# A change to a kernel

A Trainium2 kernel in Tile. Each change is traced through the code before it is run; then its result is given, and at the end why.

## The inputs

From the reference program:

~~~python
D_MODEL = 2048
BATCH = 1
SEQ = 512
DEPTH = 1
DEC_BATCH = 8
DEC_SEQ = 4
PAST_LEN = 4096
PAGE_SIZE = 128
MIX_WIDTH = D_MODEL
ATTN_WIDTH = MIX_WIDTH // 2
POOL_WIDTH = MIX_WIDTH - ATTN_WIDTH
HEAD_DIM = 64
N_HEADS_A = ATTN_WIDTH // HEAD_DIM
DILATED_CONFIGS = ((128, 1), (512, 4), (2048, 16))
MAX_WINDOW = max(w for w, _ in DILATED_CONFIGS)
BLOCK = 128
POOL_WINDOWS = (2, 4, 8, 16)
N_POOL_GROUPS = len(POOL_WINDOWS)
POOL_GROUP_DIM = POOL_WIDTH // N_POOL_GROUPS
POOL_STATE = max(POOL_WINDOWS) - 1
NUM_BUCKETS = 32
MAX_DISTANCE = MAX_WINDOW
D_FF = -(-8 * D_MODEL // (3 * 256)) * 256
IN_COLS = 3 * ATTN_WIDTH + POOL_WIDTH
EPS = 1e-6
kernel_name = "hymba_dilated_pool_decoder_step"
_drawn_inputs = setup_inputs
def setup_inputs(seed: int = 0) -> dict:
    key = jax.random.key(seed)
    ks = jax.random.split(key, 16)
    win_cache = min(MAX_WINDOW, PAST_LEN)
    nrm = jax.random.normal
    f32 = jnp.float32
    return {
        "x_prompt": nrm(ks[0], (BATCH, SEQ, D_MODEL), f32),
        "x_sample": nrm(ks[1], (DEC_BATCH, DEC_SEQ, D_MODEL), f32),
        "cache_k": nrm(ks[2], (DEPTH, DEC_BATCH, win_cache, N_HEADS_A, HEAD_DIM), f32),
        "cache_v": nrm(ks[3], (DEPTH, DEC_BATCH, win_cache, N_HEADS_A, HEAD_DIM), f32),
        "state_pool": nrm(ks[4], (DEPTH, DEC_BATCH, POOL_STATE, POOL_WIDTH), f32),
        "rel_bias": 0.5 * nrm(ks[5], (NUM_BUCKETS, N_HEADS_A), f32),
        "norm_mix": 1.0 + 0.05 * nrm(ks[6], (DEPTH, D_MODEL), f32),
        "w_in": nrm(ks[7], (DEPTH, D_MODEL, IN_COLS), f32) * D_MODEL ** -0.5,
        "w_pool": nrm(ks[8], (DEPTH, N_POOL_GROUPS, POOL_GROUP_DIM, POOL_GROUP_DIM), f32) * POOL_GROUP_DIM ** -0.5,
        "pool_scale": 1.0 + 0.05 * nrm(ks[9], (DEPTH, POOL_WIDTH), f32),
        "w_out": nrm(ks[10], (DEPTH, MIX_WIDTH, D_MODEL), f32) * MIX_WIDTH ** -0.5,
        "norm_ffn": 1.0 + 0.05 * nrm(ks[11], (DEPTH, D_MODEL), f32),
        "w_gate": nrm(ks[12], (DEPTH, D_MODEL, D_FF), f32) * D_MODEL ** -0.5,
        "w_up": nrm(ks[13], (DEPTH, D_MODEL, D_FF), f32) * D_MODEL ** -0.5,
        "w_down": nrm(ks[14], (DEPTH, D_FF, D_MODEL), f32) * D_FF ** -0.5,
        "norm_final": 1.0 + 0.05 * nrm(ks[15], (D_MODEL,), f32),
    }
def setup_inputs(seed=0):
    import zlib
    import numpy as np
    out = dict(_drawn_inputs(seed))
    spreads = {}
    factors = {}
    for name, (base, spread) in spreads.items():
        noise = np.random.default_rng([zlib.crc32(name.encode()), seed]).standard_normal(out[name].shape)
        drawn = base * np.exp(spread * noise) if base else spread * noise
        out[name] = __import__('jax').numpy.asarray(drawn.astype(out[name].dtype))
    for name, factor in factors.items():
        out[name] = (out[name] * factor).astype(out[name].dtype)
    return out
~~~

## The kernel

This version passes the check below. Parts that the changes do not touch are left out, as marked.

~~~python
import math
from collections import deque
from contextlib import ExitStack
import numpy as np
import concourse.bass as bass
import concourse.tile as tile
from concourse import mybir
F32 = mybir.dt.float32
F32R = mybir.dt.float32r
AF = mybir.ActivationFunctionType
ALU = mybir.AluOpType
AX = mybir.AxisListType
PSUM = bass.MemoryType.PSUM
DRAM = bass.MemoryType.DRAM
P = 128
DM = 2048
KT = DM // P
SEQ = 512
DB, DT = 8, 4
NS = DB * DT
TOK = SEQ + NS
HALF = TOK // 2
H, DH = 16, 64
FF = 5632
NFF = FF // P
NB = 32
WC = 2048
EPS = 1e-6
NEG = -1.0e30
CONFIGS = ((128, 1), (512, 4), (2048, 16))
POOL_W = (2, 4, 8, 16)
PST = 15
KEYS = [i for i in range(WC - 512) if i % 16 < DT] + list(range(WC - 512, WC))
NK = len(KEYS)
NJ = NK // P
NL = NK + NS
HL = NL // 2
NK1 = HL - NS
PIECE = 2048
U_ORDER = [6, 7, 4, 5, 2, 3, 0, 1]
CHUNK = 11
def bucket(d):
    if d < NB // 2:
        return max(d, 0)
    v = np.log(np.float32(d) / np.float32(NB // 2)) / np.float32(math.log(WC / (NB // 2))) * np.float32(NB // 2)
    return min(NB // 2 + int(v), NB - 1)
def mult(d):
    return sum(1 for w, s in CONFIGS if 0 <= d <= w and d % s == 0)
def split12(x):
    m, e = np.frexp(np.float64(x))
    hi = np.ldexp(np.round(m * 4096) / 4096, e)
    return np.float32(hi), np.float32(np.float64(x) - hi)
def constants():
    c = {}
# ... lines 55 to 87 left out
    c["sel"] = sel
    c["delta"] = (r[:, None] // NB == np.arange(DT)[None]).astype(np.float32)
    vm = (rb[:, None, None] % 4 == np.arange(4)[None, :, None]) & (rl[:, None, None] == np.arange(P)[None, None] // 64)
    c["vmask"] = vm.astype(np.float32)
    c["sel64"] = ((rh * 32 + rb * 4 + rt)[:, None] == np.arange(64)[None]).astype(np.float32)
    c["rcnt"] = np.ascontiguousarray(np.broadcast_to(1.0 / np.arange(1, 17, dtype=np.float32), (P, 16)))
    c["ident"] = np.eye(P, dtype=np.float32)
    return c
class Stream:
    def __init__(self, nc, pool, units, width, ahead_dma, ahead_prep, held):
        self.nc, self.pool, self.units, self.width = nc, pool, units, width
        self.ahead_dma, self.ahead_prep, self.held = ahead_dma, ahead_prep, held
        self.nd = self.np = self.nu = 0
        self.raw, self.parts = {}, {}
    def load(self, upto):
        while self.nd < min(len(self.units), upto):
            ap = self.units[self.nd]
            t = self.pool.tile([P, self.width, P], F32, tag="raw", name="raw", bufs=self.ahead_dma)
            self.nc.sync.dma_start(t[:, :ap.shape[1]], ap)
            self.raw[self.nd] = (t, ap.shape[1])
            self.nd += 1
    def prep(self, upto):
        nc = self.nc
        bufs = self.ahead_prep + self.held
        while self.np < min(len(self.units), upto):
            self.load(self.np + 1)
            t, n = self.raw.pop(self.np)
            hi = self.pool.tile([P, self.width, P], F32R, tag="whi", name="whi", bufs=bufs)
            lo = self.pool.tile([P, self.width, P], F32R, tag="wlo", name="wlo", bufs=bufs)
            nc.scalar.activation(hi[:, :n], t[:, :n], AF.Copy)
            nc.vector.tensor_sub(lo[:, :n], t[:, :n], hi[:, :n].bitcast(F32))
            self.parts[self.np] = (hi, lo, n)
            self.np += 1
    def next(self):
        self.prep(self.nu + 1 + self.ahead_prep)
        self.load(self.np + self.ahead_dma)
        r = self.parts.pop(self.nu)
        self.nu += 1
        return r
def program(ctx, tc, a):
    nc = tc.nc
    ctx.enter_context(tc.manual_schedule())
    def pool(name, side="left", **k):
        return tc.tile_pool(name=name, bufs=1, side=side, **k)
    cst = ctx.enter_context(pool("cst"))
    dr = ctx.enter_context(tc.tile_pool(name="dr", bufs=1, space=DRAM))
    pacc = ctx.enter_context(tc.tile_pool(name="pacc", bufs=1, space=PSUM))
    dma = nc.sync.dma_start
    gains = cst.tile([P, 3, KT], F32, name="gains")
    nc.scalar.dma_start(gains, a["gains"])
    ones = cst.tile([P, P], F32, name="ones")
    nc.gpsimd.memset(ones, 1.0 / DM)
    fd = dr.tile([H, P, 640], F32, name="fd")
    mixd = [dr.tile([P, TOK], F32, name=f"mixd{i}") for i in range(KT)]
    x1d = [dr.tile([P, TOK], F32, name=f"x1d{i}") for i in range(KT)]
    def two(t):
        return t.rearrange("p (a b) -> p a b", a=2)
    def acc_tile():
        return pacc.tile([P, 2, 512], F32, tag="acc", name="acc", bufs=2)
    def mm3(acc, wh, wl, xh, xl, i, kt, start, stop):
        for h in range(2):
            c = slice(h * HALF, (h + 1) * HALF)
            o = acc[:, h, :HALF]
            nc.tensor.matmul(o, wh[:, i, :], xh[:, kt, c], start=start, stop=False)
            nc.tensor.matmul(o, wh[:, i, :], xl[:, kt, c], start=False, stop=False)
            nc.tensor.matmul(o, wl[:, i, :], xh[:, kt, c], start=False, stop=stop)
    def inv_rms(pool, ssum, banks, out):
        v = pool.tile([P, TOK], F32, name="rv", tag="rv")
        s = pool.tile([P, TOK], F32, name="rs", tag="rs")
        for h in range(2):
            c = slice(h * HALF, (h + 1) * HALF)
            nc.tensor.matmul(banks[h][:, :HALF], ones, ssum[:, c], start=True, stop=True)
            nc.vector.tensor_scalar(v[:, c], banks[h][:, :HALF], EPS, None, op0=ALU.add)
        nc.scalar.activation(s, v, AF.Sqrt)
        nc.vector.reciprocal(out, s)
# ... lines 163 to 166 left out
    UW = 4
    NU = KT // UW
# ... lines 169 to 172 left out
    order += [24 + ft for ft in u_order]
    col = lambda w, nt, u: w[nt][:, UW * u:UW * u + UW, :]
    units = []
    for u in range(NU):
        units += [col(a["w_in"], nt, u) for nt in order[:2]]
    for nt in order[2:]:
        units += [col(a["w_in"], nt, u) for u in range(NU)]
    for i in range(KT // 2):
        for nt in (i, i + KT // 2):
            units += [col(a["w_out"], nt, u) for u in range(NU)]
    chunks = [(c, min(CHUNK, NFF - c)) for c in range(0, NFF, CHUNK)]
    pa = ExitStack()
    wpa = ctx.enter_context(pool("wpa"))
    ws = Stream(nc, wpa, units, UW, 4, 3, 2)
    hp_ = pa.enter_context(pool("hp"))
    hH = hp_.tile([P, KT, TOK], F32R, name="hH")
    hL = hp_.tile([P, KT, TOK], F32R, name="hL")
    rinv = hp_.tile([P, TOK], F32, name="rinv")
    ep = pa.enter_context(pool("ep"))
    psx = ExitStack()
    pS = psx.enter_context(tc.tile_pool(name="pS", bufs=1, space=PSUM))
    accq, acck = acc_tile(), acc_tile()
    with pool("st", side="right") as sp:
        rb33 = sp.tile([NB + 1, H], F32, name="rb33")
        nc.gpsimd.memset(rb33, 1.0)
        nc.scalar.dma_start(rb33[:NB], a["rel_bias"])
        c33 = sp.tile([NB + 1, 640], F32, name="c33")
        nc.scalar.dma_start(c33, a["c33"])
        f_sb = ep.tile([H, 640], F32, name="f_sb", tag="pm")
        fps = pS.tile([P, 2, 512], F32, tag="samp", name="fps")
        for i in range(2):
            nc.tensor.matmul(fps[:H, i, :320], rb33, c33[:, 320 * i:320 * i + 320], start=True, stop=True)
        ssum = sp.tile([P, TOK], F32, name="ssum")
        xts = [None] * KT
        def load_x(lo, hi):
            for kt in range(lo, hi):
                xts[kt] = sp.tile([P, TOK], F32, name="xt", tag="xt", bufs=KT)
                dma(xts[kt], a["xT"][kt])
        def norm_step(kt):
            x = xts[kt]
            gcol = gains[:, 0, kt:kt + 1]
            nc.scalar.activation(hH[:, kt, :], x, AF.Copy, scale=gcol)
            nc.vector.scalar_tensor_tensor(hL[:, kt, :], x, gcol, hH[:, kt, :].bitcast(F32), op0=ALU.mult,
                                           op1=ALU.subtract)
        def square_step(kt):
            if kt == 0:
                nc.scalar.activation(ssum, xts[kt], AF.Square)
            else:
                sq = sp.tile([P, TOK], F32, name="sq", tag="sq", bufs=2)
                nc.scalar.activation(sq, xts[kt], AF.Square)
                nc.vector.tensor_add(ssum, ssum, sq)
        load_x(0, 1)
        ws.load(2)
        load_x(1, 4)
        ws.load(4)
        load_x(4, 8)
        ws.load(5)
        load_x(8, KT)
        nc.vector.tensor_copy(f_sb.rearrange("p (a b) -> p a b", a=2), fps[:H, :, :320])
        norm_step(0)
        ws.prep(2)
        norm_step(1)
        for u in range(NU):
            wq, wk = ws.next(), ws.next()
            for i in range(UW):
                kt = UW * u + i
                if kt + 2 < KT:
                    norm_step(kt + 2)
                square_step(kt)
                for acc, w in ((accq, wq), (acck, wk)):
                    mm3(acc, w[0], w[1], hH, hL, i, kt, kt == 0, kt == KT - 1)
        dma(fd, f_sb[:, None, :].to_broadcast([H, P, 640]))
        inv_rms(sp, ssum, [pS.tile([P, 512], F32, tag=t, name="racc") for t in "ST"], rinv)
    ra = ExitStack()
    at = ra.enter_context(pool("at", side="right"))
    pieces = []
    for g in range(4):
        for kh in range(2):
            for bl in range(4):
                pieces.append((a["ck0"] if kh == 0 else a["ck1"])[g, bl])
        for j in range(NJ):
            pieces.append(a["cv"][g, j])
    NBUF = 3
    loaded = deque()
    state = {"n": 0}
    ident = at.tile([P, P], F32, name="ident")
    rb4 = at.tile([P, H], F32, name="rb4")
    delta = at.tile([P, DT], F32, name="delta")
    bohR = at.tile([P, NL], F32R, name="bohR")
    browR = at.tile([16, NL], F32R, name="browR")
    selR = at.tile([16, P], F32R, name="selR")
    vmask = at.tile([P, 4, P], F32, name="vmask")
    sel64 = at.tile([P, 64], F32, name="sel64")
    btH = at.tile([P, 4, P], F32R, name="btH")
    btL = at.tile([P, 4, P], F32R, name="btL")
    qz = [at.tile([P, 2, 160], F32, name=f"qz{i}") for i in range(4)]
    qd = [at.tile([P, 2, 32], F32, name=f"qd{i}") for i in range(4)]
    kn = [at.tile([P, NS], F32, name=f"kn{i}") for i in range(4)]
    vn = [at.tile([P, P], F32, name=f"vn{i}") for i in range(4)]
    pt7 = at.tile([P, P], F32, name="pt7")
    kvp = [None]
    def load_piece():
        n = state["n"]
        if n < len(pieces):
            src = pieces[n]
            t = kvp[0].tile([P, PIECE], F32, tag="kv", name="kv", bufs=NBUF)
            w = src.shape[1] * src.shape[2]
            v = t[:, :w].rearrange("p (c k) -> p c k", c=src.shape[1])
            dma(v, src)
            loaded.append(v)
            state["n"] = n + 1
    def setup_steps():
        for t in qz + qd + vn + [pt7]:
            nc.gpsimd.memset(t, 0.0)
        with pool("tmp", side="right") as tmp:
# ... lines 288 to 291 left out
            boh = tmp.tile([P, NL], F32, name="boh")
            dma(boh, a["boh"])
            brow = tmp.tile([16, NL], F32, name="brow")
            dma(brow, a["brow"])
            sel = tmp.tile([16, P], F32, name="sel")
# ... lines 297 to 300 left out
            rbH = tmp.tile([P, H], F32R, name="rbH")
            rbL = tmp.tile([P, H], F32R, name="rbL")
            nc.scalar.activation(rbH, rb4, AF.Copy)
            nc.vector.tensor_sub(rbL, rb4, rbH.bitcast(F32))
            nc.scalar.activation(bohR, boh, AF.Copy)
            nc.scalar.activation(browR, brow, AF.Copy)
            nc.scalar.activation(selR, sel, AF.Copy)
            yield
            for src, dst in ((rbH, btH), (rbL, btL)):
                for g in range(4):
                    for hpl in range(2):
                        for hl in range(2):
                            h = 4 * g + 2 * hpl + hl
                            o = dst[:, g, hpl * 64:hpl * 64 + 64].rearrange("p (b l t) -> p b l t", b=DB, l=2)[:, :, hl]
                            nc.vector.tensor_scalar(o, delta[:, None, :].to_broadcast([P, DB, DT]),
                                                    src[:, h:h + 1].bitcast(F32), None, op0=ALU.mult)
                    if g % 2:
                        yield
        kvp[0] = ra.enter_context(pool("kvp", side="right"))
        for _ in range(NBUF):
            load_piece()
        yield
    qT, kT, vT, spl = {}, {}, {}, {}
    def q_out(hp, acc):
        qT[hp] = ep.tile([P, TOK], F32, name="qT", tag="tA")
        nc.vector.scalar_tensor_tensor(two(qT[hp]), acc[:, :, :HALF], DH ** -0.5, two(rinv), op0=ALU.mult, op1=ALU.mult)
    def k_out(hp, acc):
        kT[hp] = ep.tile([P, TOK], F32, name="kT", tag="tB")
        nc.vector.tensor_mul(two(kT[hp]), acc[:, :, :HALF], two(rinv))
        dma(a["k"][hp], kT[hp])
    def v_out(hp, acc):
        vT[hp] = at.tile([P, TOK], F32, name="vT", tag="vT", bufs=2)
        nc.vector.tensor_mul(two(vT[hp]), acc[:, :, :HALF], two(rinv))
        dma(a["v"][hp], vT[hp])
    def spread(hp):
# ... lines 336 to 346 left out
        for n, s in (("q", q), ("k", k)):
            hi = at.tile([P, SEQ], F32R, name=n + "h", tag=n + "h")
            lo = at.tile([P, SEQ], F32R, name=n + "l", tag=n + "l")
# ... lines 350 to 353 left out
    def prompt_steps(hp):
# ... lines 355 to 357 left out
        for s in range(2):
            t = at.tile([P, SEQ], F32, name="th", tag=f"th{s}")
            dma(t, bass.AP(tensor=fd.tensor, offset=fd.offset + (2 * hp + s) * P * 640 + 127, ap=[[639, P], [1, SEQ]]))
            th.append(t)
        pt = pS.tile([P, 4, P], F32, tag="T", name="tps")
        for j in range(4):
            nc.tensor.transpose(pt[:, j], v[:, j * P:(j + 1) * P], ident)
        vtok = at.tile([P, 4, P], F32, name="vtok", tag="vtok")
        nc.vector.tensor_copy(vtok, pt)
        yield
        pt = pS.tile([P, 4, P], F32, tag="T", name="tps")
# ... lines 369 to 371 left out
        ptt = [at.tile([P, 3, SEQ], F32, name="ptt", tag=f"ptt{s}") for s in range(2)]
        probs, sms = {}, {}
        def scores(n):
# ... lines 375 to 378 left out
            ps = pS.tile([P, 512], F32, tag="S", name="S")
# ... lines 380 to 383 left out
            prob = at.tile([P, SEQ], F32, name="prob", tag="prob", bufs=3)
            sm = at.tile([P, 4], F32, name="sm", tag="sm", bufs=4)
# ... lines 386 to 390 left out
        def scaled(n):
            w = (n // 2 + 1) * P
            sm = sms.pop(n)
            nc.vector.reciprocal(sm[:, 3:4], sm[:, 2:3])
            nc.vector.tensor_scalar(probs[n][:, :w], probs[n][:, :w], sm[:, 3:4], None, op0=ALU.mult)
        def turned(n):
            i, s = divmod(n, 2)
            prob = probs.pop(n)
            pt = pS.tile([P, 4, P], F32, tag="T", name="tps")
            for j in range(i + 1):
                nc.tensor.transpose(pt[:, j], prob[:, j * P:(j + 1) * P], ident)
            m = min(i + 1, 3)
            nc.vector.tensor_copy(ptt[s][:, :m, i * P:(i + 1) * P], pt[:, :m])
            if i == 3:
                nc.scalar.activation(ptt[s][:, 1, :P], pt[:, 3], AF.Copy)
# ... lines 406 to 413 left out
        po = pS.tile([P, 512], F32, tag="S", name="O")
# ... lines 415 to 421 left out
        m = at.tile([P, SEQ], F32, name="mp", tag="mp")
# ... lines 423 to 425 left out
    def sample_steps(g):
        ps = pS.tile([P, 2, 512], F32, tag="samp", name="SS")
# ... lines 428 to 447 left out
        sm = at.tile([P, 4], F32, name="sm", tag="sms", bufs=2)
        prob = at.tile([P, NL], F32, name="sprob", tag="sprob")
# ... lines 450 to 457 left out
        ptr = at.tile([P, NJ, P], F32, name="ptr", tag="ptr")
        for half in range(2):
            pt = pS.tile([P, 4, P], F32, tag="T", name="tps")
# ... lines 461 to 472 left out
        pot = pS.tile([P, 2, 512], F32, tag="samp", name="SO")
# ... lines 474 to 487 left out
        vm = at.tile([P, 4, P], F32, name="vm", tag="vm")
# ... lines 489 to 492 left out
        m = at.tile([P, 64], F32, name="ms", tag="ms")
# ... lines 494 to 498 left out
    PAD = 16
    psc = ep.tile([P, 8], F32, name="psc")
    rcnt = ep.tile([P, 16], F32, name="rcnt")
    def u_out(ft, acc):
        g, w = ft // 2, POOL_W[ft // 2]
        st = ep.tile([P, DB, PST], F32, name="st", tag="st")
        dma(st, a["state"][:, ft])
        u = ep.tile([P, PAD + TOK], F32, name="u", tag="tA")
# ... lines 507 to 510 left out
        uc = ep.tile([P, DB, PST + DT], F32, name="uc", tag="uc")
# ... lines 512 to 515 left out
        z = ep.tile([P, TOK], F32, name="z", tag="tB")
        cur, sh, lvl = u, 1, 0
        while sh < w:
            lo = PAD - (w - 2 * sh)
            nxt = ep.tile([P, PAD + SEQ], F32, name="ps", tag=f"ps{lvl % 2}")
# ... lines 521 to 528 left out
        cur, sh, lvl = uc, 1, 0
        while sh < w:
            lo = PST - (w - 2 * sh)
            nxt = ep.tile([P, DB, PST + DT], F32, name="ss", tag=f"ss{lvl % 2}")
            nc.vector.tensor_add(nxt[:, :, lo:], cur[:, :, lo:], cur[:, :, lo - sh:PST + DT - sh])
            cur, sh, lvl = nxt, 2 * sh, lvl + 1
        nc.vector.scalar_tensor_tensor(z[:, SEQ:].rearrange("p (b t) -> p b t", b=DB), cur[:, :, PST:], 1.0 / w,
                                       uc[:, :, PST:], op0=ALU.mult, op1=ALU.subtract)
        yield
        if ft % 2 == 0:
            zH[g] = ep.tile([P, 2, TOK], F32R, name="zH", tag="zH")
            zL[g] = ep.tile([P, 2, TOK], F32R, name="zL", tag="zL")
        nc.scalar.activation(zH[g][:, ft % 2], z, AF.Copy)
        nc.vector.tensor_sub(zL[g][:, ft % 2], z, zH[g][:, ft % 2].bitcast(F32))
    wpp = {}
    def pool_weights(g):
        raw = ep.tile([P, 2, 256], F32, name="wpr", tag="wpr")
        dma(raw, a["w_pool"][:, g])
        wH = ep.tile([P, 2, 256], F32R, name="wpH", tag="wpH")
        wL = ep.tile([P, 2, 256], F32R, name="wpL", tag="wpL")
        nc.scalar.activation(wH, raw, AF.Copy)
        nc.vector.tensor_sub(wL, raw, wH.bitcast(F32))
        wpp[g] = (wH, wL)
    def pool_out(g, psum, done):
        wH, wL = wpp.pop(g)
        for n in range(2):
            m = ep.tile([P, TOK], F32, name="pm", tag="pm")
            for h in range(2):
                o = psum[0].tile([P, 512], F32, tag="T", name="pout", bufs=psum[1])[:, :HALF]
                c = slice(h * HALF, (h + 1) * HALF)
                f = slice(n * P, (n + 1) * P)
                for i in range(2):
                    nc.tensor.matmul(o, wH[:, i, f], zH[g][:, i, c], start=(i == 0), stop=False)
                    nc.tensor.matmul(o, wH[:, i, f], zL[g][:, i, c], start=False, stop=False)
                    nc.tensor.matmul(o, wL[:, i, f], zH[g][:, i, c], start=False, stop=(i == 1))
                nc.vector.tensor_scalar(m[:, c], o, psc[:, 2 * g + n:2 * g + n + 1], None, op0=ALU.mult)
            done(8 + 2 * g + n, m)
            yield
    def project(acc):
        for u in range(NU):
            wh, wl, _ = ws.next()
            for i in range(UW):
                kt = UW * u + i
                mm3(acc, wh, wl, hH, hL, i, kt, kt == 0, kt == KT - 1)
                yield
    def run(gen, n=10 ** 6):
        r = 0
        for _ in range(n):
            r = next(gen, -1)
            if r == -1:
                return -1
        return r or 0
    def finish(queue):
        while queue:
            run(queue.pop())
    SPAN = 3 * KT
    S_FROM, S_TO = 2 * SPAN, 29 * KT
    S_STEPS, P_STEPS = 4 * 16, 16
    clock = {"d": 2 * KT, "s": 0, "p": 0}
    samples = deque()
    prompt = [setup_steps()]
    def tick(lo, hi):
        clock["d"] += 1
        d = clock["d"]
        while prompt and clock["p"] < (d - lo) * P_STEPS / (hi - lo):
            clock["p"] += 1
            if run(prompt[0], 1) < 0:
                prompt.pop()
        while samples and clock["s"] < (d - S_FROM) * S_STEPS / (S_TO - S_FROM):
            r = run(samples[0], 1)
            if r < 0:
                samples.popleft()
            elif r == 0:
                break
            clock["s"] += 1
    for hp in range(8):
        for what, out in enumerate((q_out, k_out, v_out)):
            if hp == 0 and what < 2:
                continue
            acc = acc_tile() if hp else pS.tile([P, 2, 512], F32, tag="samp", name="acc0")
# ... lines 609 to 616 left out
        spread(hp)
        prompt.append(prompt_steps(hp))
        if hp % 2:
            samples.append(sample_steps(hp // 2))
    dma(psc, a["pool_scale"])
    dma(rcnt, a["rcnt"])
    def to_dram(kt, m):
        dma(mixd[kt], m)
    def mix_in(kt, t):
        nc.scalar.activation(mH[:, kt], t, AF.Copy)
        nc.vector.tensor_sub(mL[:, kt], t, mH[:, kt].bitcast(F32))
    staged = deque()
    def mix_load():
        if mixes:
            kt = mixes.popleft()
            t = mp.tile([P, TOK], F32, name="mst", tag="mt", bufs=5)
            dma(t, mixd[kt])
            staged.append((kt, t))
    pb = ExitStack()
    ctx_b = ExitStack()
    mixes = deque()
    pools = deque()
    pp = [pS, 1]
    for n, ft in enumerate(u_order):
        if n == 6:
            finish(prompt)
            while samples:
                run(samples.popleft())
            ra.close()
            psx.close()
            mp = pb.enter_context(pool("mp", side="right"))
            mH = mp.tile([P, KT, TOK], F32R, name="mH")
            mL = mp.tile([P, KT, TOK], F32R, name="mL")
            pp[:] = [pb.enter_context(tc.tile_pool(name="pw", bufs=1, space=PSUM)), 2]
# ... lines 651 to 654 left out
        for i, _ in enumerate(project(acc)):
            tick(8 * SPAN, 8 * SPAN + 3 * KT)
            if pools and run(pools[0], 1) < 0:
                pools.popleft()
            if staged and i % 2 and (n > 6 or i > 5):
                mix_in(*staged.popleft())
                mix_load()
        if n % 2 == 0:
            pool_weights(ft // 2)
        pools.append(u_out(ft, acc))
        run(pools[0], 1)
        if n % 2:
            pools.append(pool_out(ft // 2, pp, to_dram if n < 4 else mix_in))
    m_order = list(range(8)) + [8 + f for f in u_order]
    HK = KT // 2
    T1, T2, T3, T4, B11, B21 = range(6)
    bH = bL = None
    xs = {}
    nts = [nt for i in range(HK) for nt in (i, i + HK)]
    def load_x2(n):
        if n < KT:
            xs[n] = mp.tile([P, TOK], F32, name="xr", tag="mt", bufs=5)
            dma(xs[n], a["xT"][nts[n]])
    load_x2(0)
    for n, nt in enumerate(nts):
        load_x2(n + 1)
        acc = acc_tile()
        for u in range(NU):
            wh, wl, _ = ws.next()
            for i in range(UW):
                j = UW * u + i
                if pools and run(pools[0], 1) < 0:
                    pools.popleft()
                mm3(acc, wh, wl, mH, mL, i, m_order[j], j == 0, j == KT - 1)
        if bH is None:
            assert not pools
            pa.close()
            bp = ctx_b.enter_context(pool("bp"))
            bH = bp.tile([P, 6, HK, HALF], F32R, name="bH")
            bL = bp.tile([P, 6, HK, HALF], F32R, name="bL")
            rinv2 = bp.tile([P, TOK], F32, name="rinv2")
            ssum2 = bp.tile([P, TOK], F32, name="ssum2")
        x1 = mp.tile([P, TOK], F32, name="x1", tag="mt", bufs=5)
        nc.vector.tensor_add(two(x1), acc[:, :, :HALF], two(xs.pop(n)))
        dma(x1d[nt], x1)
        if n % 2 == 0:
            h = mp.tile([P, 2, TOK], F32, name="h", tag="h")
        nc.scalar.activation(h[:, n % 2], x1, AF.Copy, scale=gains[:, 1, nt:nt + 1])
        if n == 0:
            nc.scalar.activation(ssum2, x1, AF.Square)
        else:
            sq = mp.tile([P, TOK], F32, name="sq2", tag="mt", bufs=5)
            nc.scalar.activation(sq, x1, AF.Square)
            nc.vector.tensor_add(ssum2, ssum2, sq)
        if n % 2:
            k = n // 2
            t = mp.tile([P, 4, HALF], F32, name="t", tag="t")
            q = lambda i, j: h[:, i, j * HALF:(j + 1) * HALF]
            nc.vector.tensor_sub(t[:, 0], q(0, 1), q(0, 0))
            nc.vector.tensor_sub(t[:, 1], q(1, 1), t[:, 0])
            nc.vector.tensor_sub(t[:, 2], q(1, 1), q(0, 1))
            nc.vector.tensor_sub(t[:, 3], q(1, 0), t[:, 1])
            nc.scalar.activation(bH[:, 4:, k], h[:, :, :HALF], AF.Copy)
            nc.vector.tensor_sub(bL[:, 4:, k], h[:, :, :HALF], bH[:, 4:, k].bitcast(F32))
            nc.scalar.activation(bH[:, :4, k], t, AF.Copy)
            nc.vector.tensor_sub(bL[:, :4, k], t, bH[:, :4, k].bitcast(F32))
    HF = NFF // 2
    class Winograd:
        P1, P2, P6, P5, P7, P4, P3 = range(7)
        ORDER = (P2, P6, P5, P7, P1, P4, P3)
        def __init__(self, pairs, raw, ops, sums, out):
            self.pairs, self.raw, self.ops, self.sums, self.out = pairs, raw, ops, sums, out
            seq = [(0, self.P1)]
            for i in range(len(pairs)):
                for p in self.ORDER:
                    seq.append((i + 1, p) if p == self.P1 else (i, p))
            self.seq = [x for x in seq if x[0] < len(pairs)]
            self.np, self.nl, self.q, self.s, self.parts, self.bank, self.cp = 0, 0, {}, {}, {}, {}, {}
        def load(self, upto):
            while self.nl < min(upto, len(self.pairs)):
                i = self.nl
                for what in ("a11", "a12", "a21", "a22"):
                    for u in range(2):
                        self.load_unit(i, what, u)
                self.nl += 1
        def load_unit(self, i, what, u):
            if (i, what, u) in self.q:
                return
            pool, tag, bufs = self.raw[what]
            t = pool.tile([P, UW, P], F32, name=what, tag=tag, bufs=bufs)
            w, n0, n1 = self.pairs[i]
            k = (HK if what[2] == "2" else 0) + UW * u
            dma(t, w[n1 if what[1] == "2" else n0][:, k:k + UW, :])
            self.q[i, what, u] = t
        def prep(self, upto):
            while self.np < min(upto, 2 * len(self.seq)):
                (i, p), u = self.seq[self.np // 2], self.np % 2
                r = lambda what: self.q[i, what, u]
                new = lambda tag: self.sums.tile([P, UW, P], F32, name=tag, tag=tag, bufs=2)
                if p == self.P1:
                    x = r("a11")
                elif p == self.P2:
                    x = r("a12")
                elif p == self.P6:
                    s1, x = new("s1"), new("s2")
                    nc.vector.tensor_add(s1, r("a21"), r("a22"))
                    nc.vector.tensor_sub(x, s1, r("a11"))
                    self.s[i, 1, u], self.s[i, 2, u] = s1, x
                elif p == self.P5:
                    x = self.s.pop((i, 1, u))
                elif p == self.P7:
                    x = new("s3")
                    nc.vector.tensor_sub(x, r("a11"), r("a21"))
                    del self.q[i, "a21", u], self.q[i, "a11", u]
                elif p == self.P4:
                    x = self.q.pop((i, "a22", u))
                else:
                    x = new("s3")
                    nc.vector.tensor_sub(x, self.q.pop((i, "a12", u)), self.s.pop((i, 2, u)))
                hi = wpa.tile([P, UW, P], F32R, tag="whi", name="whi", bufs=5)
                lo = wpa.tile([P, UW, P], F32R, tag="wlo", name="wlo", bufs=5)
                nc.scalar.activation(hi, x, AF.Copy)
                nc.vector.tensor_sub(lo, x, hi.bitcast(F32))
                self.parts[self.np] = (hi, lo)
                self.np += 1
        def run(self, between=None):
            for n, (i, p) in enumerate(self.seq):
                if p == self.P1:
                    self.load(i + 2)
                name = {self.P2: "Y", self.P5: "Z", self.P3: "Z"}.get(p, "X")
                start = p in (self.P1, self.P2, self.P5)
                if start:
                    self.bank[i, name] = pC.tile([P, 512], F32, name=name, tag=name, bufs=2 if name == "X" else 1)
                o = self.bank[i, name][:, :HALF]
                bh, bl = self.ops(p)
                for u in range(2):
                    self.prep(2 * n + u + 4)
                    wh, wl = self.parts.pop(2 * n + u)
                    for j in range(UW):
                        k = UW * u + j
                        first, last = start and k == 0, k == HK - 1
                        nc.tensor.matmul(o, wh[:, j], bh[:, k], start=first, stop=False, skip_group_check=True)
                        nc.tensor.matmul(o, wh[:, j], bl[:, k], start=False, stop=False, skip_group_check=True)
                        nc.tensor.matmul(o, wl[:, j], bh[:, k], start=False, stop=last, skip_group_check=True)
                if between:
                    between(n)
                self.out(self, i, p, o)
    fc = ExitStack()
    pC = None
    gd = [dr.tile([P, 2, TOK], F32, name=f"gd{i}") for i in range(HF)]
    pairs = [(a[w], p, p + HF) for p in range(HF) for w in ("w_gate", "w_up")]
    raws = {"a11": (wpa, "raw", 4)}
    ops = {}
    cur = {}
    def ff_out(wn, i, p, o):
        if p == wn.P1:
            cur[i] = fp.tile([P, 2, TOK], F32, name="gu", tag=f"gu{i % 2}")
        r = cur[i]
        c = lambda x, y: r[:, x, y * HALF:(y + 1) * HALF]
        if p in (wn.P1, wn.P6, wn.P7):
            t = fp.tile([P, HALF], F32, name="cp", tag=f"cp{p}")
            nc.scalar.activation(t, o, AF.Copy)
            wn.cp[i, p] = t
        if p == wn.P2:
            nc.vector.tensor_add(c(0, 0), o, wn.cp.pop((i, wn.P1)))
        elif p == wn.P7:
            nc.vector.tensor_add(c(1, 1), wn.bank[i, "Z"][:, :HALF], wn.cp.pop((i, wn.P7)))
        elif p == wn.P4:
            nc.scalar.activation(c(1, 0), o, AF.Copy)
        elif p == wn.P3:
            nc.vector.tensor_add(c(0, 1), o, wn.cp.pop((i, wn.P6)))
            r2 = rinv2[:, None, :].to_broadcast([P, 2, TOK])
            nc.vector.tensor_mul(r, r, r2)
            if i % 2 == 0:
                nc.scalar.activation(r, r, AF.Silu)
            else:
                g = cur.pop(i - 1)
                nc.vector.tensor_mul(g, g, r)
                dma(gd[i // 2], g)
                del cur[i]
    wn = Winograd(pairs, raws, lambda p: ops[p], None, ff_out)
    wn.load_unit(0, "a11", 0)
    wn.load_unit(0, "a11", 1)
    wn.prep(2)
    pb.close()
    fp = fc.enter_context(pool("fp", side="right"))
    pC = fc.enter_context(tc.tile_pool(name="pC", bufs=1, space=PSUM))
    for w in ("a12", "a21", "a22"):
        raws[w] = (fp, w, 4)
    wn.sums = fp
    wn.load(1)
    b22H = fp.tile([P, HK, HALF], F32R, name="b22H")
    b22L = fp.tile([P, HK, HALF], F32R, name="b22L")
    for p, n in ((wn.P1, B11), (wn.P2, B21), (wn.P6, T2), (wn.P5, T1), (wn.P7, T3), (wn.P4, T4)):
        ops[p] = (bH[:, n], bL[:, n])
    ops[wn.P3] = (b22H, b22L)
    b22 = {}
    def between(n):
        if n == 0:
            racc = acc_tile()
            inv_rms(fp, ssum2, (racc[:, 0], racc[:, 1]), rinv2)
        if n < 4:
            for k in (2 * n, 2 * n + 1):
                b22[k] = fp.tile([P, HALF], F32, name="b22", tag="b22", bufs=4)
                dma(b22[k], x1d[HK + k][:, HALF:])
        if 1 <= n < 5:
            for k in (2 * n - 2, 2 * n - 1):
                gcol = gains[:, 1, HK + k:HK + k + 1]
                nc.scalar.activation(b22H[:, k], b22[k], AF.Copy, scale=gcol)
                nc.vector.scalar_tensor_tensor(b22L[:, k], b22[k], gcol, b22H[:, k].bitcast(F32), op0=ALU.mult,
                                               op1=ALU.subtract)
    wn.run(between)
    fc.close()
    ctx_b.close()
    fq = ctx.enter_context(pool("fq"))
    pac2 = ctx.enter_context(tc.tile_pool(name="pac2", bufs=1, space=PSUM))
    ws = Stream(nc, wpa, [a["w_down"][nt][:, k:min(k + UW, c + n), :] for c, n in chunks for nt in range(KT)
                          for k in range(c, c + n, UW)], UW, 4, 3, 2)
    ws.prep(1)
    x2 = fq.tile([P, KT, TOK], F32, name="x2")
    ssum3 = fq.tile([P, TOK], F32, name="ssum3")
    rinv3 = fq.tile([P, TOK], F32, name="rinv3")
    parts = {}
    def load_g(c):
        c0, n = chunks[c]
        gH = fq.tile([P, CHUNK, TOK], F32R, name="gH", tag="gH", bufs=2)
        gL = fq.tile([P, CHUNK, TOK], F32R, name="gL", tag="gL", bufs=2)
        parts[c] = (gH, gL)
        for f in range(n):
            t = fq.tile([P, TOK], F32, name="gst", tag="gst", bufs=3)
            dma(t, gd[(c0 + f) % HF][:, (c0 + f) // HF])
            nc.scalar.activation(gH[:, f], t, AF.Copy)
            nc.vector.tensor_sub(gL[:, f], t, gH[:, f].bitcast(F32))
            yield
    flip = [0]
    def acc4():
        flip[0] ^= 1
        if flip[0]:
            return pac2.tile([P, 2, 512], F32, tag="acc2", name="acc2", bufs=2)
        return acc_tile()
# ... lines 895 to 897 left out
    for ci, (c0, n) in enumerate(chunks):
        gH, gL = parts.pop(ci)
        last = ci == len(chunks) - 1
        ahead = load_g(ci + 1) if not last else None
        for nt in range(KT):
            acc = acc4()
            k = 0
            while k < n:
                wh, wl, m = ws.next()
                for i in range(m):
                    mm3(acc, wh, wl, gH, gL, i, k, k == 0, k == n - 1)
                    k += 1
            if ahead and nt > 1:
                run(ahead, 1)
            nc.vector.tensor_add(two(x2[:, nt]), acc[:, :, :HALF], two(x2[:, nt]))
            if last:
                if nt == 0:
                    nc.scalar.activation(ssum3, x2[:, nt], AF.Square)
                else:
                    sq = fq.tile([P, TOK], F32, name="sq3", tag="sq3", bufs=2)
                    nc.scalar.activation(sq, x2[:, nt], AF.Square)
                    nc.vector.tensor_add(ssum3, ssum3, sq)
    racc = acc4()
    inv_rms(fq, ssum3, (racc[:, 0], racc[:, 1]), rinv3)
    for nt in range(KT):
        nc.vector.scalar_tensor_tensor(x2[:, nt], x2[:, nt], gains[:, 2, nt:nt + 1], rinv3, op0=ALU.mult, op1=ALU.mult)
        dma(a["y"][nt], x2[:, nt])
def kernel(**inputs):
# ... lines 926 to 929 left out
    def tiles(w):
        k, n = w.shape
        return con(w.reshape(k // P, P, n // P, P).transpose(2, 1, 0, 3))
# ... lines 933 to 954 left out
    a = {n: nc.dram_tensor(n, v.shape, mybir.dt.from_np(v.dtype), kind="ExternalInput").ap() for n, v in ins.items()}
    for n, s in outs.items():
        a[n] = nc.dram_tensor(n, s, F32, kind="ExternalOutput").ap()
# ... lines 958 to 964 left out
    sp = res["sp"].reshape(8 * P, DB, PST).transpose(1, 2, 0)
    return (con(y[:SEQ])[None], con(y[SEQ:]).reshape(DB, DT, DM),
            con(k[:SEQ]).reshape(1, 1, SEQ, H, DH), con(v[:SEQ]).reshape(1, 1, SEQ, H, DH), con(pp)[None, None],
            con(k[SEQ:]).reshape(1, DB, DT, H, DH), con(v[SEQ:]).reshape(1, DB, DT, H, DH), con(sp)[None])
~~~

## The check

Each version is built for the chip and then run in the instruction-level simulator with its race detector on. The run must end, and the outputs must be finite and agree with the reference within bounds. A version can fail by a data race, a semaphore race, a deadlock, NaN or inf, wrong values, a read of memory that it has not written, or a refusal by the build. The simulator fills memory that was never written with NaN and refuses most reads of bytes that still belong to an earlier tile. Tile gives a tile its slot at its first write; tiles of one tag take their slots in the order in which the code first writes them, while other ready work may be reordered; a deadlock over slots is found when the kernel is built.

## Change 1, to the kernel above

~~~diff
--- before.py
+++ after.py
@@ -97,7 +97,7 @@
     def __init__(self, nc, pool, units, width, ahead_dma, ahead_prep, held):
         self.nc, self.pool, self.units, self.width = nc, pool, units, width
         self.ahead_dma, self.ahead_prep, self.held = ahead_dma, ahead_prep, held
-        self.nd = self.np = self.nu = 0
+        self.nd = self.nh = self.np = self.nu = 0
         self.raw, self.parts = {}, {}
     def load(self, upto):
         while self.nd < min(len(self.units), upto):
@@ -109,12 +109,17 @@
     def prep(self, upto):
         nc = self.nc
         bufs = self.ahead_prep + self.held
-        while self.np < min(len(self.units), upto):
-            self.load(self.np + 1)
-            t, n = self.raw.pop(self.np)
-            hi = self.pool.tile([P, self.width, P], F32R, tag="whi", name="whi", bufs=bufs)
-            lo = self.pool.tile([P, self.width, P], F32R, tag="wlo", name="wlo", bufs=bufs)
-            nc.scalar.activation(hi[:, :n], t[:, :n], AF.Copy)
+        upto = min(len(self.units), upto)
+        while self.np < upto:
+            while self.nh < min(len(self.units), self.np + 2):
+                self.load(self.nh + 1)
+                t, n = self.raw.pop(self.nh)
+                hi = self.pool.tile([P, self.width, P], F32R, tag="whi", name="whi", bufs=bufs)
+                nc.scalar.activation(hi[:, :n], t[:, :n], AF.Copy)
+                self.parts[self.nh] = (t, hi, n)
+                self.nh += 1
+            t, hi, n = self.parts[self.np]
+            lo = self.pool.tile([P, self.width, P], F32R, tag="wlo", name="wlo", bufs=bufs - 1)
             nc.vector.tensor_sub(lo[:, :n], t[:, :n], hi[:, :n].bitcast(F32))
             self.parts[self.np] = (hi, lo, n)
             self.np += 1
@@ -667,7 +672,7 @@
             pools.append(pool_out(ft // 2, pp, to_dram if n < 4 else mix_in))
     m_order = list(range(8)) + [8 + f for f in u_order]
     HK = KT // 2
-    T1, T2, T3, T4, B11, B21 = range(6)
+    B11, B21, T2, T1, T3, T4 = range(6)
     bH = bL = None
     xs = {}
     nts = [nt for i in range(HK) for nt in (i, i + HK)]
@@ -690,8 +695,8 @@
             assert not pools
             pa.close()
             bp = ctx_b.enter_context(pool("bp"))
-            bH = bp.tile([P, 6, HK, HALF], F32R, name="bH")
-            bL = bp.tile([P, 6, HK, HALF], F32R, name="bL")
+            bH = [bp.tile([P, HK, HALF], F32R, name=f"bH{i}") for i in range(6)]
+            bL = [bp.tile([P, HK, HALF], F32R, name=f"bL{i}") for i in range(6)]
             rinv2 = bp.tile([P, TOK], F32, name="rinv2")
             ssum2 = bp.tile([P, TOK], F32, name="ssum2")
         x1 = mp.tile([P, TOK], F32, name="x1", tag="mt", bufs=5)
@@ -714,10 +719,9 @@
             nc.vector.tensor_sub(t[:, 1], q(1, 1), t[:, 0])
             nc.vector.tensor_sub(t[:, 2], q(1, 1), q(0, 1))
             nc.vector.tensor_sub(t[:, 3], q(1, 0), t[:, 1])
-            nc.scalar.activation(bH[:, 4:, k], h[:, :, :HALF], AF.Copy)
-            nc.vector.tensor_sub(bL[:, 4:, k], h[:, :, :HALF], bH[:, 4:, k].bitcast(F32))
-            nc.scalar.activation(bH[:, :4, k], t, AF.Copy)
-            nc.vector.tensor_sub(bL[:, :4, k], t, bH[:, :4, k].bitcast(F32))
+            for n, x in ((B11, q(0, 0)), (B21, q(1, 0)), (T1, t[:, 0]), (T2, t[:, 1]), (T3, t[:, 2]), (T4, t[:, 3])):
+                nc.scalar.activation(bH[n][:, k], x, AF.Copy)
+                nc.vector.tensor_sub(bL[n][:, k], x, bH[n][:, k].bitcast(F32))
     HF = NFF // 2
     class Winograd:
         P1, P2, P6, P5, P7, P4, P3 = range(7)
@@ -729,7 +733,9 @@
                 for p in self.ORDER:
                     seq.append((i + 1, p) if p == self.P1 else (i, p))
             self.seq = [x for x in seq if x[0] < len(pairs)]
-            self.np, self.nl, self.q, self.s, self.parts, self.bank, self.cp = 0, 0, {}, {}, {}, {}, {}
+            self.np = self.nh = self.nl = 0
+            self.q, self.s, self.parts, self.bank, self.cp = {}, {}, {}, {}, {}
+            self.later = deque()
         def load(self, upto):
             while self.nl < min(upto, len(self.pairs)):
                 i = self.nl
@@ -747,8 +753,18 @@
             dma(t, w[n1 if what[1] == "2" else n0][:, k:k + UW, :])
             self.q[i, what, u] = t
         def prep(self, upto):
-            while self.np < min(upto, 2 * len(self.seq)):
-                (i, p), u = self.seq[self.np // 2], self.np % 2
+            upto = min(upto, 2 * len(self.seq))
+            while self.np < upto:
+                while self.nh < min(2 * len(self.seq), self.np + 2):
+                    self.high()
+                x, hi = self.parts[self.np]
+                lo = wpa.tile([P, UW, P], F32R, tag="wlo", name="wlo", bufs=4)
+                nc.vector.tensor_sub(lo, x, hi.bitcast(F32))
+                self.parts[self.np] = (hi, lo)
+                self.np += 1
+        def high(self):
+            if True:
+                (i, p), u = self.seq[self.nh // 2], self.nh % 2
                 r = lambda what: self.q[i, what, u]
                 new = lambda tag: self.sums.tile([P, UW, P], F32, name=tag, tag=tag, bufs=2)
                 if p == self.P1:
@@ -772,11 +788,9 @@
                     x = new("s3")
                     nc.vector.tensor_sub(x, self.q.pop((i, "a12", u)), self.s.pop((i, 2, u)))
                 hi = wpa.tile([P, UW, P], F32R, tag="whi", name="whi", bufs=5)
-                lo = wpa.tile([P, UW, P], F32R, tag="wlo", name="wlo", bufs=5)
                 nc.scalar.activation(hi, x, AF.Copy)
-                nc.vector.tensor_sub(lo, x, hi.bitcast(F32))
-                self.parts[self.np] = (hi, lo)
-                self.np += 1
+                self.parts[self.nh] = (x, hi)
+                self.nh += 1
         def run(self, between=None):
             for n, (i, p) in enumerate(self.seq):
                 if p == self.P1:
@@ -788,7 +802,9 @@
                 o = self.bank[i, name][:, :HALF]
                 bh, bl = self.ops(p)
                 for u in range(2):
-                    self.prep(2 * n + u + 4)
+                    self.prep(2 * n + u + 3)
+                    if self.later:
+                        self.later.popleft()()
                     wh, wl = self.parts.pop(2 * n + u)
                     for j in range(UW):
                         k = UW * u + j
@@ -808,7 +824,7 @@
     cur = {}
     def ff_out(wn, i, p, o):
         if p == wn.P1:
-            cur[i] = fp.tile([P, 2, TOK], F32, name="gu", tag=f"gu{i % 2}")
+            cur[i] = fp.tile([P, 2, TOK], F32, name="gu", tag=f"gu{i % 2}", bufs=2 - i % 2)
         r = cur[i]
         c = lambda x, y: r[:, x, y * HALF:(y + 1) * HALF]
         if p in (wn.P1, wn.P6, wn.P7):
@@ -823,19 +839,20 @@
             nc.scalar.activation(c(1, 0), o, AF.Copy)
         elif p == wn.P3:
             nc.vector.tensor_add(c(0, 1), o, wn.cp.pop((i, wn.P6)))
-            r2 = rinv2[:, None, :].to_broadcast([P, 2, TOK])
-            nc.vector.tensor_mul(r, r, r2)
+            for n in range(2):
+                wn.later.append(lambda n=n: nc.vector.tensor_mul(r[:, n], r[:, n], rinv2))
             if i % 2 == 0:
-                nc.scalar.activation(r, r, AF.Silu)
+                wn.later.append(lambda: nc.scalar.activation(r, r, AF.Silu))
             else:
                 g = cur.pop(i - 1)
-                nc.vector.tensor_mul(g, g, r)
-                dma(gd[i // 2], g)
                 del cur[i]
+                for n in range(2):
+                    wn.later.append(lambda n=n: nc.vector.tensor_mul(g[:, n], g[:, n], r[:, n]))
+                wn.later.append(lambda: dma(gd[i // 2], g))
     wn = Winograd(pairs, raws, lambda p: ops[p], None, ff_out)
     wn.load_unit(0, "a11", 0)
     wn.load_unit(0, "a11", 1)
-    wn.prep(2)
+    wn.prep(1)
     pb.close()
     fp = fc.enter_context(pool("fp", side="right"))
     pC = fc.enter_context(tc.tile_pool(name="pC", bufs=1, space=PSUM))
@@ -846,7 +863,7 @@
     b22H = fp.tile([P, HK, HALF], F32R, name="b22H")
     b22L = fp.tile([P, HK, HALF], F32R, name="b22L")
     for p, n in ((wn.P1, B11), (wn.P2, B21), (wn.P6, T2), (wn.P5, T1), (wn.P7, T3), (wn.P4, T4)):
-        ops[p] = (bH[:, n], bL[:, n])
+        ops[p] = (bH[n], bL[n])
     ops[wn.P3] = (b22H, b22L)
     b22 = {}
     def between(n):
@@ -864,6 +881,8 @@
                 nc.vector.scalar_tensor_tensor(b22L[:, k], b22[k], gcol, b22H[:, k].bitcast(F32), op0=ALU.mult,
                                                op1=ALU.subtract)
     wn.run(between)
+    while wn.later:
+        wn.later.popleft()()
     fc.close()
     ctx_b.close()
     fq = ctx.enter_context(pool("fq"))
@@ -881,7 +900,7 @@
         gL = fq.tile([P, CHUNK, TOK], F32R, name="gL", tag="gL", bufs=2)
         parts[c] = (gH, gL)
         for f in range(n):
-            t = fq.tile([P, TOK], F32, name="gst", tag="gst", bufs=3)
+            t = fq.tile([P, TOK], F32, name="gst", tag="gst", bufs=6)
             dma(t, gd[(c0 + f) % HF][:, (c0 + f) // HF])
             nc.scalar.activation(gH[:, f], t, AF.Copy)
             nc.vector.tensor_sub(gL[:, f], t, gH[:, f].bitcast(F32))
~~~

### Trace

1. Hunks in order.
 - `Stream.__init__` gains counter `nh`.
 - `Stream.prep` writes tag "whi" (5 slots) up to two units past `np`, and tag "wlo" gets `bufs - 1` = 4 slots.
 - B/T indices are renumbered; `bH` and `bL` become lists of six [P, 8, 272] tiles, with a per-operand fill loop.
 - `Winograd` splits `prep` and `high`, "wlo" has 4 slots, lookahead is +3, and a `later` deque is added.
 - `ff_out` gives "gu0" two slots and defers the `rinv2` multiplies, Silu, gate multiply and DMA.
 - `wn.prep(1)` replaces `prep(2)`, `ops` index the lists, `later` is drained after the run, and "gst" grows from 3 to 6.

2. Does the `Stream` lookahead fit when one unit is held? In `project`, `next` calls `prep(nu + 4)`. The last pass has `np = nu + 3`, so `nh` rises to `nu + 5`. Live hi units are nu..nu+4, five tiles in five slots. Live lo units are nu..nu+3, four in four. Both fit exactly, and the older unit's matmuls are already issued. The same holds for `w_out` and `w_down`.

3. Does it fit in the first projection, where `wq, wk = ws.next(), ws.next()` holds two units? By hand:
 - `ws.prep(2)`: np=0 writes hi0, hi1 and lo0; np=1 writes hi2 and lo1. Now np=2, nh=3.
 - First `next`, nu=0, `prep(4)`: np=2 writes hi3 and lo2; np=3 writes hi4 and lo3. Now np=4, nh=5, all five hi slots and all four lo slots are taken. Unit 0 is popped.
 - Second `next`, nu=1, `prep(5)`: np=4 writes hi5 and lo4.
 hi5 is the sixth "whi" tile and needs hi0's slot. lo4 is the fifth "wlo" tile and needs lo0's slot. Neither is free: unit 0 is `wq`, and its products with the two halves are written only in the `for i in range(UW)` loop below. The earlier code ended at index 4 for both tags in five slots, an exact fit.

4. Is a wait for a later-written reader enough to stop the program, or does it merely delay it? `ws.load(5)` already writes five "raw" tiles into four slots; raw4's DMA on the sync queue waits for hi0 and lo0, which are written later but on ACT and DVE. Those need only raw0 and free first slots, so that wait ends. A wait across queues is therefore harmless unless it closes a loop.

5. Does the hi5 wait close one? hi0 is freed only after `mm3(..., i=3, kt=3)` has read `wh[:, 3, :]`. That matmul reads `hH[:, 3]`, written by `norm_step(3)`, called at kt=1. Before the second `next` only `norm_step(0)` and `norm_step(1)` have been written. So on ACT the order is hi5, then `norm_step(2)`, then `norm_step(3)`. The Trainium skill's PSUM page gives ScalarE and VectorE queues as strict FIFO, so an instruction standing at hi5 blocks those behind it. The chain is: hi5 waits for unit 0's kt=3 matmul, that matmul waits for `hH[:, 3]`, and that activation stands behind hi5.

6. DVE has a second loop. lo4's `tensor_sub` waits for lo0's last reader at kt=3, which sits with readers of `hL[:, 3]`. That slice is made by the `scalar_tensor_tensor` of `norm_step(3)`, behind lo4 on DVE. Thus lo4 alone would also stop the kernel, even with hi5 absent.

7. Could reordering dissolve it? `norm_step(2)` and `norm_step(3)` do not depend on hi5 or lo4 as data, so a scheduler free to lift ready work above them would break both loops. However, `program` enters `tc.manual_schedule()`, and the text interleaves every engine by hand. The name indicates that written order is kept. The Trainium skill does not say what this call does, so some doubt remains.

8. B/T renumbering: each name is used consistently. B11 gets q(0,0), B21 gets q(1,0), T1..T4 get t[:,0..3], and `ops` maps P1, P2, P6, P5, P7, P4 as before. The inner `for n, x` overwrites the outer `n`, but `k = n // 2` is already computed, nothing after it in that trip reads `n`, and `enumerate` resets it. Values stay right.

9. `Winograd.prep(m + 3)`: the last pass has np=m+2, so hi reaches index m+3 (four live in five slots) and lo reaches m+2 (three live in four). One unit is held, so no repeat of step 3. `wn.prep(1)` writes hi0, hi1 and lo0, needing only the two a11 units already loaded; `sums` is None and is not touched by P1. The popped `a22` entries keep their tile in `parts` until lo is written. "s3" for P3 follows P7's two lo subtractions on DVE.

10. `later`: P3 of an even pair appends three items, of an odd pair five. Two are taken per product and fourteen per pair, so the deque empties before the next P3. Defaults bind `n`; `r`, `g` and `i` belong to each `ff_out` call. `rinv2` is written in `between(0)`. "gu0" of pair 2 is first written at P2 while pair 0's tile still serves the deferred multiply; the second slot covers it. "gu1" of pair 3 is first written long after pair 1's items. The last items are drained before `fc.close()`.

11. Space: the feed-forward phase grows by 4352 bytes and loses 2048. Its printed total is 704 + 26624 + 108800 + 79296 = 215424 bytes. The passing code's overlap of `mp` and `bp` holds 704 + 28672 + 108800 + 89216 = 227392, so the larger figure already fits. Splitting `bH` adds nothing, since 6 × 8704 = 52224. "gst" adds 6528 to a phase far below that.

12. Weighing: the Winograd, operand and deferral changes hold. The first fault met is at the second `ws.next()` of the first projection, where hi5 and lo4 each need a slot held by `wq` while standing ahead of the work that would let `wq` finish. With written order kept this is certain and should be found as a slot deadlock during the build. Only a scheduler that moves `norm_step` ahead would save it.

Verdict before the run: it deadlocks (chance of passing: 13 in 100).

### Result

The version deadlocked.

~~~text
DeadlockException: Deadlock detected!
Tile wlo_205 (needed by I-206, InstTensorTensor from kernel.py::123) is waiting for a slot of tag 'wlo' (without tag= or offset=, a tile's tag is its name) of pool 'wpa' (bufs=4); all of that tag's slots are held by wlo_181, wlo_185, wlo_191, wlo_195.
Tile raw_207 (needed by I-208, InstDMACopy from kernel.py::106) is waiting for a slot of tag 'raw' (without tag= or offset=, a tile's tag is its name) of pool 'wpa' (bufs=4); all of that tag's slots are held by raw_156, raw_197, raw_199, raw_201.
Tile whi_203 (needed by I-204, InstActivation from kernel.py::118) is waiting for a slot of tag 'whi' (without tag= or offset=, a tile's tag is its name) of pool 'wpa' (bufs=5); all of that tag's slots are held by whi_177, whi_179, whi_183, whi_189, whi_193.
If the tiles on a line above must be live at the same time, raise bufs= for their tag or give some of them another tag.
  line 977, in kernel: with tile.TileContext(nc) as tc, ExitStack() as ctx:
~~~

## Trying a fix

Step 3 already found this fault: whi_203 is hi5 with whi_177 (hi0) held, wlo_205 is lo4 with wlo_181 (lo0) held, and raw_207 waits only behind raw_156, which lo4 reads. Splitting 5 slots as lookahead 2 plus 3 costs no space.

~~~diff
--- before.py
+++ after.py
@@ -189,5 +189,5 @@
     pa = ExitStack()
     wpa = ctx.enter_context(pool("wpa"))
-    ws = Stream(nc, wpa, units, UW, 4, 3, 2)
+    ws = Stream(nc, wpa, units, UW, 4, 2, 3)
     hp_ = pa.enter_context(pool("hp"))
     hH = hp_.tile([P, KT, TOK], F32R, name="hH")
~~~

The second `next` now calls `prep(4)`: hi0 to hi4 fill 5 slots and lo0 to lo3 fill 4, so neither waits for `wq`. Later calls reuse slots whose products are written. Both tags keep their slot counts, which `Winograd` and the `w_down` stream share, and no space is added. The remaining risk is a fault hidden until now in the split `Winograd.prep`, the `later` deque or the pool space; recounting those finds none. Chance of passing: 87 in 100.

The patched version passed the check.

The pass confirms that no slot deadlock remains and that the values agree in the simulator; the patched version was not run on a chip. The patch cures the fault. It gives up one unit of lookahead for the `w_in` and `w_out` units: high parts reach `nu + 3`, not `nu + 4`, and low parts `nu + 2`. In the kernel before the change both reached `nu + 3`, so for these units the high parts run no further ahead than before and the low parts one unit less. The `w_down` stream holds one unit and keeps the full depth. No run tested the other hunks alone.

## Why change 1 failed

A tile's first write waits until a slot of its tag is free, as the message states. With the written order kept, as the name of `tc.manual_schedule()` indicates, a write that waits on ScalarE or VectorE also holds back the later work that would free its slot. Before the change both tags ended at index 4 in five slots, an exact fit with two units held.

On a chip. The build stops while the instructions are being ordered, so no program exists and nothing reaches a chip.

The trace in hindsight. The forecast before the run was right. Step 3 decided it, by counting the sixth "whi" tile and the fifth "wlo" tile; the holder counts in the message, five and four, agree. Steps 5 and 6 closed the loop through `norm_step(3)`. Step 7 rested on a guess from the name of `tc.manual_schedule()`; the result settles that no reordering rescued this case. Steps 8 to 11 found no fault in the Winograd, operand, deferral and space changes, and those stand unaltered in the patched version.

To carry over. When a prefetch loop is split so that one tag runs further ahead, or a tag loses a slot, count the live tiles per tag at the call site that holds the most units. Then see whether the work that frees a slot depends, directly or through work on other engines, on anything that stands behind the new write on its in-order engine.
